# A change to a kernel

A Trainium2 kernel in Tile. Each change is traced through the code before it is run; then its result is given, and at the end why.

## The inputs

From the reference program:

~~~python
D_MODEL = 1024
BATCH = 1
SEQ = 256
DEPTH = 2
GRID_W = 64
CTX_LEN = 256
EPS = 1e-6
ROPE_BASE = 10000.0
Q_BLOCK = 128
F32 = jnp.float32
ML_HEADS = 4
ML_DH = 64
ML_W = ML_HEADS * ML_DH
ML_CHUNK = 128
ML_COLS = 4 * ML_W + 4 * ML_HEADS
MLA_HEADS = 4
MLA_Q_RANK = 192
MLA_KV_RANK = 128
MLA_NOPE = 64
MLA_ROPE = 32
MLA_V = 64
MLA_W = MLA_HEADS * MLA_V
MLA_COLS = MLA_Q_RANK + MLA_KV_RANK + MLA_ROPE
SW_HEADS = 4
SW_KV_HEADS = 2
SW_DH = 64
SW_WINDOW = 128
SW_BLOCK = 128
SW_W = SW_HEADS * SW_DH
SW_COLS = (SW_HEADS + 2 * SW_KV_HEADS) * SW_DH
LRU_W = 256
LRU_BLOCKS = 4
LRU_BW = LRU_W // LRU_BLOCKS
LRU_CONV = 4
LRU_C = 8.0
LRU_COLS = 2 * LRU_W
D_IN = ML_COLS + MLA_COLS + SW_COLS + LRU_COLS
D_MIX = ML_W + MLA_W + SW_W + LRU_W
COL_SPLITS = (ML_COLS, ML_COLS + MLA_COLS, ML_COLS + MLA_COLS + SW_COLS)
D_FF = 2816
N_EXPERTS = 8
TOP_K = 2
D_FF_EXPERT = 3584
kernel_name = 'hybrid_mlstm_mla_swa_rglru_moe_dit'
~~~

The reference program's inputs, by name, type and shape:

~~~text
x: float32 [1, 256, 1024]
c: float32 [1, 1024]
ctx: float32 [1, 256, 1024]
c_ctx: float32 [1024]
ada_w: float32 [2, 1024, 6144]
ada_b: float32 [2, 6144]
norm_mix: float32 [2, 1024]
norm_ffn: float32 [2, 1024]
w_in: float32 [2, 1024, 2416]
w_out: float32 [2, 1024, 1024]
ml_gate_b: float32 [2, 16]
ml_out_norm: float32 [2, 256]
mla_q_norm: float32 [2, 192]
mla_w_uq: float32 [2, 192, 384]
mla_kv_norm: float32 [2, 128]
mla_w_ukv: float32 [2, 128, 512]
mla_q_gain: float32 [2, 96]
mla_k_gain: float32 [2, 96]
sw_q_gain: float32 [2, 64]
sw_k_gain: float32 [2, 64]
sw_sink: float32 [2, 4]
lru_conv_w: float32 [2, 4, 256]
lru_conv_b: float32 [2, 256]
lru_wa: float32 [2, 2, 4, 64, 64]
lru_ba: float32 [2, 2, 256]
lru_wx: float32 [2, 2, 4, 64, 64]
lru_bx: float32 [2, 2, 256]
lru_lam: float32 [2, 2, 256]
ffn_w13: float32 [1, 1024, 5632]
ffn_w2: float32 [1, 2816, 1024]
moe_router: float32 [1, 1024, 8]
moe_router_b: float32 [1, 8]
moe_w13: float32 [1, 8, 1024, 7168]
moe_w2: float32 [1, 8, 3584, 1024]
~~~

## The kernel

This version passes the check below. Parts that the changes do not touch are left out, as marked.

~~~python
from contextlib import ExitStack, contextmanager
from itertools import chain
import numpy as np
import concourse.bass as bass
import concourse.tile as tile
from concourse import mybir
F32 = mybir.dt.float32
F32R = mybir.dt.float32r
I32 = mybir.dt.int32
AF = mybir.ActivationFunctionType
OP = mybir.AluOpType
AX = mybir.AxisListType
PSUM = bass.MemoryType.PSUM
D = 1024
KD = 8
NT = 512
# ... lines 17 to 28 left out
OFF, SPAN = {}, {}
# ... lines 30 to 37 left out
def shape_constants():
    c = np.zeros((128, NCONST), np.float32)
    def put(name, a):
        _, _, o, w = OFF[name]
# ... lines 42 to 51 left out
    rows, cols = pos // 64, pos % 64
    def rope(dim):
        nf = dim // 4
        fr = (np.float32(10000.0) ** (-np.arange(nf, dtype=np.float32) / np.float32(nf))).astype(np.float32)
        cs = np.ones((4, 128, dim), np.float32)
# ... lines 57 to 64 left out
    for n, dim in (("mla", 32), ("swa", 64)):
        cs, sn = rope(dim)
        put(n + "_c", cs)
# ... lines 68 to 79 left out
    put("rev8", np.tile(8 - np.arange(8), (128, 1)))
    put("tri8", np.tile((np.arange(8)[None, :] < np.arange(8)[:, None]).reshape(1, 64), (128, 1)))
    return c
# ... lines 83 to 88 stand in the diff
class Net:
    def __init__(self, tc, I, out, dbg=None, stage=99):
        self.tc, self.nc, self.I, self.out, self.dbg, self.stage = tc, tc.nc, I, out, dbg or {}, stage
        self.es = ExitStack()
        self.cp = self.es.enter_context(tc.tile_pool(name="const", bufs=1))
        self.cst = {}
        self.n = self.nsplit = self.pool_lo = 0
    @contextmanager
    def psum(self, name, **tags):
        with self.tc.tile_pool(name=name, bufs=1, space=PSUM) as self.ps:
            self.banks = tags
            yield
    def dump(self, name, ap, rows=None):
# ... lines 102 to 104 left out
    def C(self, name):
        g, o, _, w = OFF[name]
        return self.cst[g][:, o:o + w]
# ... lines 108 to 111 left out
    def bank(self, tag="A"):
        self.n += 1
        if tag not in self.banks:
# ... lines 115 to 145 stand in the diff
        p0 = self.T2("p0", shape=(16, 128))
        p1 = self.T2("p1", shape=(128, 128))
        p2 = self.T2("p2", shape=(128, 128))
# ... lines 149 to 152 left out
        self.load_consts("base", lambda n, s: cp.tile(list(s), F32, name=n))
        self.ident = self.C("ident")
# ... lines 155 to 157 left out
        nc.scalar.activation(sl, b[:, 0:16], AF.Exp, scale=-1.0)
# ... lines 159 to 187 left out
        self.pc2 = cp.tile([128, 128], F32, name="pc2")
        for src, dst in ((p2, self.pc2), (p1, self.pc1)):
# ... lines 190 to 204 left out
    def load_x(self):
# ... lines 206 to 213 left out
        for k in range(KD):
# ... lines 215 to 217 left out
            if k % 2:
                nc.scalar.activation(self.xT[k], b, AF.Copy)
# ... lines 220 to 227 left out
    def ada_chunk(self, l, n, tag="A"):
        nc = self.nc
        b = self.bank(tag)
# ... lines 231 to 245 stand in the diff
            nc.tensor.matmul(b2[:, 2 * j:2 * j + 2], lhsT=row[:, j * 128:(j + 1) * 128],
                             rhs=self.C("sel4")[0:4], start=True, stop=True)
        nc.vector.tensor_tensor(self.mod[l][:, 4 * n:4 * n + 4, :], b2[:, 0:8].rearrange("p (j s) -> p j s", s=2),
                                self.ada_bias(l, n).to_broadcast([128, 4, 2]), op=OP.add)
    def ada_vec(self, l, n, mk, segs=(0, 1), pool_segs=()):
        nc = self.nc
        acc = mk("adaacc", (128, 2, 512))
        for u in range(2):
            r = mk("adav", (128, 4, 512))
            nc.sync.dma_start(r, self.ada_src(l, n, u))
            for k in range(4):
                for m in segs:
                    sc = self.sl[:, 8 * m + 4 * u + k:8 * m + 4 * u + k + 1]
# ... lines 259 to 283 left out
                nc.tensor.matmul(b, lhsT=self.C("ones"), rhs=acc[:, 0], start=True, stop=True)
# ... lines 285 to 292 left out
    def make_h(self, l, which, mk, segs=(0, 1)):
        nc = self.nc
        c0 = 0 if 0 in segs else 256
        t0 = c0 // 128
        a = self.amod[l, which]
        sh = 24 * which
# ... lines 299 to 306 left out
            nc.tensor.matmul(b[:, t:t + 1], lhsT=self.ssq[:, t * 128:(t + 1) * 128], rhs=self.C("ones")[:, 0:1], start=True, stop=True)
        rc = self.sm(f"rc{l}{which}", (128, 4))
        self.rstd(rc[:, t0:], b[:, t0:4], D)
        rs = self.bank()
# ... lines 311 to 313 left out
        nc.tensor.matmul(rs[:, c0:], lhsT=self.C("ones"), rhs=dg[:, c0:], start=True, stop=True)
        for k in range(KD):
            h = xa[k][:, c0:]
            nc.vector.tensor_tensor(h, h, rs[:, c0:], op=OP.mult)
            for s in segs:
                c, m = SEGS[s], 1 - s
                v = xa[k][:, c]
                nc.scalar.activation(v, v, AF.Identity, bias=self.mod[l][:, sh + k, m:m + 1])
            hh.append(mk(f"hh{k}", F32R))
            hl.append(mk(f"hl{k}", F32R))
            nc.scalar.activation(hh[k][:, c0:], h, AF.Copy)
            nc.vector.tensor_tensor(hl[k][:, c0:], h, hh[k][:, c0:].bitcast(F32), op=OP.subtract)
        return hh, hl
    def square_x(self, k, c0=0):
        nc = self.nc
        if k == 0:
            nc.scalar.activation(self.ssq[:, c0:], self.xT[k][:, c0:], AF.Square)
        else:
            sq = self.wp.tile([128, NT], F32, name="sqx", tag="sqx", bufs=1)
            nc.scalar.activation(sq[:, c0:], self.xT[k][:, c0:], AF.Square)
            nc.vector.tensor_tensor(self.ssq[:, c0:], self.ssq[:, c0:], sq[:, c0:], op=OP.add)
    def mm3(self, out, whi, wlo, hhi, hlo, start, stop):
        t = self.nc.tensor
# ... lines 337 to 343 stand in the diff
        return self.mp.tile(list(shape), F32, name=name, tag="t4", bufs=self.N4)
    def T6(self, name, shape):
        return self.mp.tile(list(shape), F32, name=name, tag="t6", bufs=self.N6)
    def win_unit(self, l, segs, name):
# ... lines 348 to 354 stand in the diff
        hi, lo = w
        bk = self.bank()
        for k in range(KD):
            self.mm3(bk[0:b - a, c0:], hi[:, k, a:b], lo[:, k, a:b], self.hh[k][:, c0:], self.hl[k][:, c0:],
                     k == 0, k == KD - 1)
        return bk
    def proj_N(self, w, t, W):
        hi, lo = w
        bk = self.bank()
        T = self.nc.tensor
        s = slice(t * 128, (t + 1) * 128)
        for k in range(KD):
            T.matmul(bk[:, :W], lhsT=self.hh[k][:, s], rhs=hi[:, k, :], start=(k == 0), stop=False)
            T.matmul(bk[:, :W], lhsT=self.hh[k][:, s], rhs=lo[:, k, :], start=False, stop=False)
            T.matmul(bk[:, :W], lhsT=self.hl[k][:, s], rhs=hi[:, k, :], start=False, stop=(k == KD - 1))
        return bk
    def emit_y(self, i, y, c0):
        nc, mp = self.nc, self.mp
        hi = self.T2(f"yh{i}", F32R)
        lo = self.T2(f"yl{i}", F32R)
# ... lines 375 to 377 left out
    def rstd(self, out, ss, dim):
        V = self.nc.vector
        n = ss.shape[-1]
        x, u = (self.mp.tile([128, n], F32, name=f"nw{i}", tag=f"nw{i}", bufs=2) for i in range(2))
        yi = self.mp.tile([128, n], I32, name="nwi", tag="nwi", bufs=2)
        y = yi.bitcast(F32)
        V.tensor_scalar(x, ss, 1.0 / dim, EPS, op0=OP.mult, op1=OP.add)
        V.tensor_scalar(yi, x.bitcast(I32), 1, None, op0=OP.logical_shift_right)
        V.tensor_scalar(yi, yi, -1.0, 1597463007.0, op0=OP.mult, op1=OP.add)
        for i in range(3):
            V.tensor_tensor(u, y, y, op=OP.mult)
            V.scalar_tensor_tensor(u, u, -0.5, x, op0=OP.mult, op1=OP.mult)
            V.scalar_tensor_tensor(out if i == 2 else y, u, 1.5, y, op0=OP.add, op1=OP.mult)
    def tables(self, l):
        nc, mp = self.nc, self.mp
# ... lines 393 to 406 left out
    def mlstm_gates(self, l, gs):
        nc, mp = self.nc, self.mp
# ... lines 409 to 415 left out
        V = nc.vector
        nc.scalar.activation(lf, bf[0:64], AF.Abs)
        nc.scalar.activation(lf, lf, AF.Exp, scale=-1.0)
        nc.scalar.activation(lf, lf, AF.Ln, bias=1.0)
        V.scalar_tensor_tensor(lf, bf[0:64], 0.0, lf, op0=OP.min, op1=OP.subtract)
        one = self.C("ones")[0:32, 0:1]
# ... lines 422 to 428 left out
        ones = lambda d, s: self.C("ones")[32 * d:32 * d + 32, 0:1].to_broadcast([32, 512 if d == 0 else 256])
# ... lines 430 to 432 left out
        V.tensor_tensor(bb, bb, mm, op=OP.add)
# ... lines 434 to 443 left out
        nc.scalar.activation(self.mrow[0], mm, AF.Copy)
        V.tensor_tensor(self.mrow[1], mm, self.mrow[0].bitcast(F32), op=OP.subtract)
    def mlstm_consts(self):
        nc, mp = self.nc, self.mp
# ... lines 448 to 452 left out
        for d in range(2):
            for i in range(2):
                nc.vector.tensor_copy(self.maskr[:, d, i], self.C("mask_b" if d else "mask_f"))
    def mlstm(self, l, full):
        nc, mp = self.nc, self.mp
        V = nc.vector
        tt = (0, 1, 2, 3) if full else (2, 3)
        nt, t0 = len(tt), tt[0]
        c0 = t0 * 128
# ... lines 462 to 470 stand in the diff
                    b = self.bank("B")
                    sel = self.selr[:, r:r + 1].to_broadcast([64, 128])
                    for i in range(2):
                        nc.tensor.matmul(b[:, c0:], lhsT=sel, rhs=self.mrow[i][:, c0:], start=(i == 0), stop=(i == 1 and not dia))
                    if dia:
                        for c in range(c0, NT, 256):
# ... lines 477 to 511 stand in the diff
            for d in range(2):
                r = 32 * d + h
                nb = self.bank("B")
                nv = nb[:, 0:nt * 65].rearrange("p (t c) -> p t c", c=65)
# ... lines 516 to 522 stand in the diff
                V.tensor_tensor(den, den, self.emcol[:, t0:, r], op=OP.max)
                V.reciprocal(den, den)
                db = den.unsqueeze(2).to_broadcast([128, nt, 64])
                if d == 0:
                    V.tensor_tensor(hs[:, :, h, :], nv[:, :, 0:64], db, op=OP.mult)
                else:
                    tmp = mp.tile([128, nt, 64], F32, name="htmp", tag="htmp", bufs=2)
                    V.tensor_tensor(tmp, nv[:, :, 0:64], db, op=OP.mult)
                    nc.gpsimd.tensor_tensor(hs[:, :, h, :], hs[:, :, h, :], tmp, op=OP.add)
        for i in range(6):
            for j, f in enumerate((decays, products, values)):
                if 0 <= i - j < 4:
                    f(i - j)
            yield
        sq = self.T4("hsq", (128, nt * 4, 64))
        hv = hs.rearrange("p t h c -> p (t h) c")
        nc.scalar.activation(sq, hv, AF.Square)
        ss = mp.tile([128, nt * 4], F32, name="hss")
        V.tensor_reduce(ss, sq, axis=AX.X, op=OP.add)
        self.rstd(ss, ss, 64)
        V.tensor_tensor(hv, hv, ss.unsqueeze(2).to_broadcast([128, nt * 4, 64]), op=OP.mult)
        for c in range(2):
# ... lines 545 to 549 left out
            cs = slice(t0 * 128, NT)
# ... lines 551 to 553 left out
    def items(self, i0, full, heads, sink=None):
        return [dict(i0=i0, h=h, head=hd, t=t, w=256 if t < 2 else 512, sink=sink, last=t == 3)
                for h, hd in enumerate(heads) for t in ((0, 1, 2, 3) if full else (2, 3))]
    def attend(self, items, full):
        nc, mp = self.nc, self.mp
        V = nc.vector
        c0 = 0 if full else 256
        obs = {}
        def scores(q):
            qT, kT, _ = q["head"]
# ... lines 564 to 625 left out
    def mla(self, l, full):
        nc, mp = self.nc, self.mp
        V = nc.vector
        t0 = 0 if full else 2
# ... lines 630 to 632 left out
        rs = self.mla_rs
        vm = self.T4("vm", (128, 4, 4, 64))
        Q = self.T6("Q", (128, nq, 4, 96))
        K = self.T6("K", (128, 4, 4, 96))
# ... lines 637 to 683 left out
        self.rope(kr, kr, ((0, 1, 160),), 0, 8, mp.tile([128, 4, 1, 32], F32, name="krt"))
# ... lines 685 to 689 left out
        for h in range(4):
            qT = self.T2(f"mqT{h}", shape=(96, NT))
            kT = self.T2(f"mkT{h}", shape=(96, NT))
# ... lines 693 to 703 left out
    def swa(self, l, full):
        nc, mp = self.nc, self.mp
        V = nc.vector
        t0 = 0 if full else 2
        X = self.swx
        Xv = X.rearrange("p t h c -> p (t h) c")
        ss = mp.tile([128, 24], F32, name="xss")
        for t in range(4):
            sq = self.T2("xsq", shape=(128, 6, 64))
            nc.scalar.activation(sq, X[:, t], AF.Square)
            V.tensor_reduce(ss[:, 6 * t:6 * t + 6], sq, axis=AX.X, op=OP.add)
        self.rstd(ss, ss, 64)
        V.tensor_tensor(Xv, Xv, ss.unsqueeze(2).to_broadcast([128, 24, 64]), op=OP.mult)
        yield
        for t in (0, 2):
            x = X[:, t:t + 2]
            self.rope(x, x, ((0, 4, 0), (4, 6, 64)), t, 16, self.T4("xtmp", (128, 2, 6, 64)))
        yield
        xt = []
        for j in range(3):
            b = self.bank("A")
            lo = t0 if j < 2 else 0
            for t in range(lo, 4):
                nc.tensor.transpose(b[:, t * 128:(t + 1) * 128], X[:, t, 2 * j:2 * j + 2, :].rearrange("p h c -> p (h c)"),
                                    self.ident)
            if j < 2:
                d = self.T2(f"swT{j}")
                nc.scalar.activation(d[:, lo * 128:], b[:, lo * 128:], AF.Copy, scale=0.125)
                xt.append(d)
                continue
            for kv in range(2):
                d = self.T2(f"swk{kv}")
                p, z = slice(64 * kv, 64 * kv + 64), slice(64 - 64 * kv, 128 - 64 * kv)
                nc.gpsimd.memset(d[z], 0.0)
                nc.scalar.activation(d[p], b[p], AF.Copy)
                xt.append(d)
        heads = []
        for kv in range(2):
            for g in range(2):
                heads.append((xt[g], xt[2 + kv], (lambda s, kv=kv: self.swv[:, s, kv, :])))
        self.todo[4] = self.items(4, full, heads, self.rowp[:, l, 192:196])
        yield
    def lru_params(self, l):
        nc, mp = self.nc, self.mp
# ... lines 748 to 758 left out
        nc.scalar.activation(t, t, AF.Exp, scale=-1.0)
# ... lines 760 to 765 left out
        nc, mp = self.nc, self.mp
        V = nc.vector
# ... lines 768 to 789 left out
    def lru_scan(self, l):
        nc, mp = self.nc, self.mp
        V = nc.vector
        sig, th, self.hsc = self.sig, {}, {}
        cd = [(c, d) for c in range(2) for d in range(2)]
        for c, d in cd:
            t = th[c, d] = self.T2("th")
            nc.scalar.activation(t, sig[c, d, 0], AF.Tanh, scale=self.nsp[:, 4 + 2 * d + c:5 + 2 * d + c])
        for c, d in cd:
            a = sig[c, d, 0]
            nc.scalar.activation(a, a, AF.Exp, scale=self.nsp[:, 2 * d + c:2 * d + c + 1])
            a2 = self.T2("a2")
            nc.scalar.activation(a2, a, AF.Square)
            V.scalar_tensor_tensor(th[c, d], a2, 1.0, th[c, d], op0=OP.add, op1=OP.mult)
        for c, d in cd:
            nc.scalar.activation(th[c, d], th[c, d], AF.Sqrt)
        for c, d in cd:
            a, b = sig[c, d, 0], th[c, d]
            V.tensor_tensor(b, b, sig[c, d, 1], op=OP.mult)
            h = sig[c, d, 1]
            if d == 0:
                V.tensor_tensor_scan(h, a, b, 0.0, op0=OP.mult, op1=OP.add)
            else:
                rv = lambda x, s: x[:, s][:, ::-1]
# ... lines 814 to 826 stand in the diff
        A = nc.scalar.activation
        V = nc.vector
        q0 = 0 if full else 256
        t0 = 0 if full else 2
# ... lines 831 to 833 left out
        T = self.T2
        w = self.win_unit(l, [(0, 1904, 256)], "wU")
        self.uT = []
        for c in range(2):
            b = self.proj_T(w, c * 128, c * 128 + 128)
            u = T(f"uT{c}")
            V.tensor_copy(u, b)
            self.uT.append(u)
        self.lru_gates(l)
        w = self.win_unit(l, [(0, 768, 256)], "wO")
        self.sigo = []
        for c in range(2):
            b = self.proj_T(w, c * 128, c * 128 + 128, q0)
            t = T(f"so{c}")
            A(t[:, q0:], b[:, q0:], AF.Sigmoid)
            self.sigo.append(t)
        self.lru_scan(l)
        w = self.win_unit(l, [(0, 2160, 256)], "wG")
        self.gg = []
        for c in range(2):
            b = self.proj_T(w, c * 128, c * 128 + 128, q0)
            t = T(f"gg{c}")
            A(t[:, q0:], b[:, q0:], AF.Gelu_apprx_tanh)
            self.gg.append(t)
        self.lru_out(full)
        self.tables(l)
        g = nc.gpsimd
        wu = self.T6("wu", (128, 1280))
        self.wukv, self.wuq = wu[:, 0:512], [wu[:, 512:896], wu[:, 896:1280]]
        g.dma_start(self.wukv, self.I["mla_w_ukv"][l])
        g.dma_start(self.wuq[0], self.I["mla_w_uq"][l, 0:128])
        g.dma_start(self.wuq[1][0:64], self.I["mla_w_uq"][l, 128:192])
        w = self.win_unit(l, [(0, 1040, 192), (192, 1360, 32), (224, 1024, 16)], "wA")
        b = self.proj_T(w, 128, 240)
        tb = self.tb = T("tb")
        A(tb[96:112], b[96:112], AF.Identity, bias=self.pc2[96:112, 74 + l:75 + l])
        A(tb[64:96], b[64:96], AF.Copy)
        A(tb[0:64, q0:], b[0:64, q0:], AF.Copy, scale=self.pc2[0:64, 68 + l:69 + l])
        sb = T("sb")
        A(sb[0:64, q0:], b[0:64, q0:], AF.Square)
        b = self.proj_T(w, 0, 128, q0)
# ... lines 875 to 890 stand in the diff
            b = self.proj_T(w, c * 128, c * 128 + 128, q0)
            t = T(f"qT{c}")
            A(t[:, q0:], b[:, q0:], AF.Copy, scale=0.125)
            self.qT.append(t)
        w = self.win_unit(l, [(0, 512, 256)], "wV")
        self.v = self.T4("v", (128, 4, 4, 65))
        nc.gpsimd.memset(self.v[:, :, :, 64:65], 1.0)
        for t in range(4):
# ... lines 899 to 946 stand in the diff
        q0 = 0 if full else 256
        for u in range(4):
            hi, lo = self.weights([128, 8, 256], "wo", self.I["w_out"][l, :, u * 256:(u + 1) * 256].rearrange("(k p) c -> p k c", p=128))
            for j in range(2):
                m = 2 * u + j
                b = self.bank()
                for k in range(KD):
                    s = slice(j * 128, j * 128 + 128)
                    self.mm3(b[:, q0:], hi[:, k, s], lo[:, k, s], self.yh[k][:, q0:], self.yl[k][:, q0:], k == 0, k == KD - 1)
                for sg in ((0, 1) if full else (1,)):
                    c = SEGS[sg]
                    nc.vector.scalar_tensor_tensor(self.xT[m][:, c], b[:, c], self.mod[l][:, 16 + m, 1 - sg:2 - sg],
                                                   self.xT[m][:, c], op0=OP.mult, op1=OP.add)
                self.square_x(m, q0)
    def ffn(self, l, fp, mk, side):
        nc = self.nc
        w13, w2 = self.I["ffn_w13"][0], self.I["ffn_w2"][0]
        for f0, nf in ((0, 8), (8, 8), (16, 6)):
# ... lines 965 to 985 stand in the diff
                    nc.vector.tensor_tensor(lo, u, hi.bitcast(F32), op=OP.subtract)
                    uh.append(hi)
                    ul.append(lo)
                if f0:
                    next(side, None)
# ... lines 991 to 993 left out
            for q in range(4):
                hi, lo = self.weights([128, nf, 256], "w2", w2[f0 * 128:(f0 + nf) * 128, q * 256:(q + 1) * 256]
                                      .rearrange("(k p) c -> p k c", p=128))
                for j in range(2):
                    m = 2 * q + j
                    s = slice(j * 128, j * 128 + 128)
                    b = self.bank()
                    for k in range(nf):
                        self.mm3(b, hi[:, k, s], lo[:, k, s], uh[k], ul[k], k == 0, k == nf - 1)
                    for sg in range(2):
# ... lines 1004 to 1011 left out
        return self.mp.tile(list(shape), dt, name=name, tag="u2", bufs=self.U2)
    def sm(self, name, shape, dt=F32):
        return self.mp.tile(list(shape), dt, name=name)
    def route(self):
        nc = self.nc
        V = nc.vector
# ... lines 1018 to 1061 left out
        ones = self.C("ones")
# ... lines 1063 to 1078 left out
        V.tensor_tensor(r1, cf, ce, op=OP.is_equal)
        V.tensor_tensor(r1, r1, self.C("tri8").rearrange("p (a b) -> p a b", b=8), op=OP.mult)
        V.tensor_tensor(r2, cf, ce, op=OP.is_gt)
        V.tensor_tensor(r1, r1, r2, op=OP.add)
        rank = self.sm("rank", (128, 8))
        V.tensor_reduce(rank, r1, axis=AX.X, op=OP.add)
# ... lines 1085 to 1089 left out
        V.tensor_tensor(r1, ro, ix.unsqueeze(1).to_broadcast([128, 8, 8]), op=OP.mult)
        V.tensor_reduce(pk[:, 0:8], r1, axis=AX.X, op=OP.add)
        V.tensor_tensor(r1, ro, cf, op=OP.mult)
# ... lines 1093 to 1109 left out
    def tokens(self):
# ... lines 1111 to 1121 left out
        bs = []
# ... lines 1123 to 1134 left out
    def gather(self, blocks):
        nc = self.nc
        W = sum(64 if hv else 128 for _, _, hv in blocks)
        G = self.mp.tile([128, 2, 256], F32R, name="G", tag="G", bufs=2)
        o = 0
        res = []
        for r, base, hv in blocks:
# ... lines 1142 to 1147 left out
            for t in range(2):
                src = G[:, t, o:o + n].bitcast(F32)
                if hv:
                    g2 = self.mp.tile([128, 2, 64], F32, name="g2", tag="g2", bufs=2)
                    nc.vector.tensor_copy(g2, src.unsqueeze(1).to_broadcast([128, 2, 64]))
                    src = g2.rearrange("p a b -> p (a b)")
# ... lines 1154 to 1158 left out
        for k in range(KD):
# ... lines 1160 to 1165 left out
            for i, q in enumerate(res):
                src = bv[:, :, q["o"]:q["o"] + q["n"]]
# ... lines 1168 to 1182 left out
    def up(self, blocks, j):
        nc = self.nc
        V = nc.vector
        reg = self.reg[blocks[0]["r"]]
        w13 = self.I["moe_w13"][0]
        bs = {}
        for i, o in enumerate((FE, 0)):
            for bl in blocks:
                bs[id(bl), i] = self.bank()
            for u in range(2):
                hi, lo = self.weights([128, 4, 512], "w13", w13[bass.ds(reg, 1), u * 512:(u + 1) * 512, o + j * 512:o + (j + 1) * 512]
# ... lines 1194 to 1203 left out
        for bl in blocks:
            bg, ba = bs[id(bl), 0], bs[id(bl), 1]
            sg, u = self.S2("sg"), self.S2("u")
# ... lines 1207 to 1218 left out
    def turn(self, blocks):
        nc = self.nc
        for bl in blocks:
# ... lines 1222 to 1226 left out
            if bl["hv"]:
                us = self.S2("us", F32R, (128, 4, 128))
                hi, lo = us[:, :, 0:64], us[:, :, 64:128]
                ut = [us]
            else:
                ut = [self.S2("uh", F32R, (128, 4, 128)), self.S2("ul", F32R, (128, 4, 128))]
                hi, lo = ut
# ... lines 1234 to 1236 left out
    def down(self, blocks, q, st):
        hi, lo = self.weights([128, 2, D], "w2", self.I["moe_w2"][0][bass.ds(self.reg[blocks[0]["r"]], 1), q * 256:(q + 1) * 256, :]
# ... lines 1239 to 1250 left out
        V = nc.vector
# ... lines 1252 to 1267 left out
    def expert(self, blocks):
        st = []
# ... lines 1270 to 1279 left out
    def moe(self):
# ... lines 1281 to 1287 left out
        for _ in big:
# ... lines 1289 to 1299 left out
        with self.tc.If(more > 0):
            for r, base, hv in ((0, 192, True), (1, 128, False), (2, 128, True), (5, 64, True), (6, 64, True)):
                for _ in self.expert(self.gather([(r, base, hv)])):
                    pass
# ... lines 1304 to 1310 left out
    def ffn_h(self, fp):
        return lambda n, dt: fp.tile([128, NT], dt, name=n, tag="t2", bufs=21)
    def run(self):
        tc = self.tc
# ... lines 1315 to 1321 stand in the diff
                self.nc.gpsimd.dma_start(self.g2row, bass.AP(tensor=s.tensor, offset=s.offset + 6 * D + 5 * D, ap=[[0, 128], [1, D]]))
                for n in range(4):
                    self.ada_chunk(0, n)
                self.scale_mod(0, 0)
                self.load_consts("mix", self.sm)
                self.hh, self.hl = self.make_h(0, 0, self.T2)
                self.mixer(0, True, (self.ada_chunk(0, n) for n in range(4, 10)))
                self.ahead = 0
                if "y" in self.dbg:
                    self.dump_y("y")
                self.w_out(0, True)
            self.ahead = 400
            self.scale_mod(0, 1)
            with pool(name="ffn0", bufs=1) as fp, pool(name="ffn0s", bufs=1) as self.mp, self.psum("pffn", A=7, C=1):
                self.hh, self.hl = self.make_h(0, 1, self.ffn_h(fp))
                mk = lambda nm, sh: fp.tile(list(sh), F32, name=nm, tag=nm, bufs=2)
                self.ffn(0, fp, mk, (self.ada_vec(1, n, mk, (0, 1) if n < 4 else (0,)) for n in range(12)))
                self.scale_mod(1, 0)
                self.scale_mod(1, 1, 1)
            with pool(name="mix1", bufs=1) as self.mp, self.psum("pmix1", A=3, B=5):
                self.load_consts("mix", self.sm)
                self.hh, self.hl = self.make_h(1, 0, self.T2)
                self.mixer(1, False)
                if "y1" in self.dbg:
# ... lines 1346 to 1352 stand in the diff
                self.moe()
        self.es.close()
    def dump_y(self, name, c0=0):
        for k in range(8):
            t = self.T2("t")
            self.nc.vector.tensor_tensor(t[:, c0:], self.yh[k][:, c0:].bitcast(F32), self.yl[k][:, c0:].bitcast(F32), op=OP.add)
            self.nc.sync.dma_start(self.dbg[name][k][:, c0:], t[:, c0:])
def kernel(**inputs):
# ... lines 1361 to 1365 left out
    I = {k: nc.dram_tensor(f"in_{k}_dram", a.shape, mybir.dt.from_np(a.dtype), kind="ExternalInput").ap()
         for k, a in arrays.items()}
    out = nc.dram_tensor("out_0_dram", (256, D), F32, kind="ExternalOutput").ap()
    with tile.TileContext(nc) as tc:
        Net(tc, I, out).run()
    r = run_bass_kernel_spmd(nc, [{f"in_{k}_dram": a for k, a in arrays.items()}], core_ids=[0])
    return r.results[0]["out_0_dram"].reshape(1, 256, D)
~~~

## The check

Each version is built for the chip and then run in the instruction-level simulator with its race detector on. The run must end, and the outputs must be finite and agree with the reference within bounds. A version can fail by a data race, a semaphore race, a deadlock, NaN or inf, wrong values, a read of memory that it has not written, or a refusal by the build. The simulator fills memory that was never written with NaN and refuses most reads of bytes that still belong to an earlier tile. Tile gives a tile its slot at its first write; tiles of one tag take their slots in the order in which the code first writes them, while other ready work may be reordered; a deadlock over slots is found when the kernel is built.

## Change 1, to the kernel above

~~~diff
--- before.py
+++ after.py
@@ -83,6 +83,8 @@
 class Parts:
     def __init__(self, tiles, n):
         self.tiles, self.n = tiles, n
+    def run(self, k, n):
+        return self.tiles[k // self.n][:, k % self.n:k % self.n + n]
     def __getitem__(self, ix):
         _, k, *rest = ix
         return self.tiles[k // self.n][(slice(None), k % self.n, *rest)]
@@ -115,31 +117,36 @@
             tag = next(iter(self.banks))
         return self.ps.tile([128, 512], F32, name=f"bank{tag}{self.n}", tag=tag, bufs=self.banks[tag])
     def load_w(self, shape, name, *parts):
-        r = self.wp.tile(shape, F32, name=name, tag="raw", bufs=self.nraw)
-        for d, src in parts:
-            self.nc.sync.dma_start(d(r), src)
-        return r
+        _, K, W = shape
+        n = min(K, self.load // W)
+        rs = []
+        for k in range(0, K, n):
+            m = min(n, K - k)
+            r = self.wp.tile([128, m, W], F32, name=name, tag="raw", bufs=self.nraw)
+            for c, src in parts:
+                self.nc.sync.dma_start(r[:, :, c], src[:, k:k + m])
+            rs.append(r)
+        return Parts(rs, n)
     def split_w(self, raw, shape, name):
-        n = shape[1] // 2
-        sh = [128, n, shape[2]]
+        _, K, W = shape
+        n = min(K, self.piece // W)
         his, los = [], []
         with self.tc.high_priority(offset=self.ahead):
-            for i in range(2):
-                src = raw[:, i * n:(i + 1) * n]
-                hi = self.wp.tile(sh, F32R, name=name + "h", tag="whi", bufs=self.nhl)
-                lo = self.wp.tile(sh, F32R, name=name + "l", tag="wlo", bufs=self.nhl)
-                self.nc.scalar.activation(hi, src, AF.Copy)
+            for k in range(0, K, n):
+                src = raw.run(k, n) if isinstance(raw, Parts) else raw[:, k:k + n]
+                hi = self.wp.tile([128, n, W], F32R, name=name + "h", tag="whi", bufs=self.nhl)
+                lo = self.wp.tile([128, n, W], F32R, name=name + "l", tag="wlo", bufs=self.nhl)
+                nc = self.nc
+                nc.scalar.activation(hi, src, AF.Copy)
                 self.nsplit += 1
-                eng = self.nc.gpsimd if self.pool_lo and self.nsplit % self.pool_lo == 0 else self.nc.vector
+                eng = nc.gpsimd if self.pool_lo and self.nsplit % self.pool_lo == 0 else nc.vector
                 eng.tensor_tensor(lo, src, hi.bitcast(F32), op=OP.subtract)
                 his.append(hi)
                 los.append(lo)
         return Parts(his, n), Parts(los, n)
-    def raw(self, name, shape):
-        return self.wp.tile(list(shape), F32, name=name, tag="raw", bufs=self.nraw)
     def weights(self, shape, name, src):
         with self.tc.high_priority(offset=self.ahead):
-            r = self.load_w(shape, name, (lambda t: t, src))
+            r = self.load_w(shape, name, (slice(None), src))
         return self.split_w(r, shape, name)
     def setup(self):
         nc, cp, I = self.nc, self.cp, self.I
@@ -231,15 +238,12 @@
         for u in range(4):
             r = self.T4("ada", (128, 2, 512))
             nc.sync.dma_start(r, self.I["ada_w"][l, u * 256:(u + 1) * 256, n * 512:(n + 1) * 512].rearrange("(k p) c -> p k c", p=128))
-            hi = self.wp.tile([128, 2, 512], F32R, name="adah", tag="whi", bufs=self.nhl)
-            lo = self.wp.tile([128, 2, 512], F32R, name="adal", tag="wlo", bufs=self.nhl)
-            nc.scalar.activation(hi, r, AF.Copy)
-            nc.vector.tensor_tensor(lo, r, hi.bitcast(F32), op=OP.subtract)
+            hi, lo = self.split_w(r, [128, 2, 512], "ada")
             for k in range(2):
                 for i, w in enumerate((hi, lo)):
                     nc.tensor.matmul(b[0:4], lhsT=self.stat[:, u * 2 + k, :], rhs=w[:, k, :],
                                      start=(u == 0 and k == 0 and i == 0), stop=(u == 3 and k == 1 and i == 1))
-        row = self.wp.tile([4, 512], F32, name="adarow", tag="adat", bufs=1)
+        row = self.T2("adarow", shape=(4, 512))
         nc.scalar.activation(row, b[0:4], AF.Copy)
         b2 = self.bank(tag)
         for j in range(4):
@@ -337,7 +341,7 @@
         t.matmul(out, lhsT=whi, rhs=hhi, start=start, stop=False)
         t.matmul(out, lhsT=whi, rhs=hlo, start=False, stop=False)
         t.matmul(out, lhsT=wlo, rhs=hhi, start=False, stop=stop)
-    N2, N4, N6 = 35, 5, 4
+    N2, N4, N6 = 41, 5, 4
     def T2(self, name, dt=F32, shape=(128, NT)):
         return self.mp.tile(list(shape), dt, name=name, tag="t2", bufs=self.N2)
     def T4(self, name, shape):
@@ -348,7 +352,7 @@
         W = sum(w for _, _, w in segs)
         with self.tc.high_priority(offset=self.ahead):
             r = self.load_w([128, 8, W], name,
-                            *[(lambda t, o=o, w=w: t[:, :, o:o + w],
+                            *[(slice(o, o + w),
                                self.I["w_in"][l, :, c:c + w].rearrange("(k p) c -> p k c", p=128)) for o, c, w in segs])
         return self.split_w(r, [128, 8, W], name)
     def proj_T(self, w, a, b, c0=0):
@@ -462,9 +466,27 @@
         see = [[[t for t in tt if t >= s] for s in range(4)],
                [[t for t in tt if s // 2 < t // 2 or (s // 2 == t // 2 and s >= t)] for s in range(4)]]
         hs = self.T4("hs", (128, nt, 4, 64))
+        place = {}
+        rows = ([(0, 0, 0, 0)], [(0, 1, 1, 0), (0, 3, 3, 3)], [(0, 2, 2, 0), (1, 3, 2, 2)], [(1, 1, 0, 0)],
+                [(1, 0, 0, 0), (1, 2, 2, 1)]) if full else \
+            ([(0, 0, 2, 0), (0, 1, 2, 2)], [(0, 2, 2, 0), (1, 3, 2, 2)], [(1, 0, 2, 0), (1, 1, 2, 2)],
+             [(0, 3, 3, 0), (1, 2, 2, 1)])
+        for i, row in enumerate(rows):
+            for d, s, t, o in row:
+                for u in see[d][s]:
+                    place[d, s, u] = i, o + u - t
         Es = {}
+        def runs(d, s, ts):
+            ts = list(ts)
+            out = []
+            for t in ts:
+                if out and out[-1][1] == t:
+                    out[-1][1] = t + 1
+                else:
+                    out.append([t, t + 1])
+            return [(a, z, *place[d, s, a]) for a, z in out]
         def decays(h):
-            E = Es[h] = [[None] * 4, [None] * 4]
+            E = Es[h] = [self.T2(f"E{i}") for i in range(len(rows))]
             for d in range(2):
                 r = 32 * d + h
                 for dia in range(2):
@@ -477,35 +499,20 @@
                             nc.tensor.matmul(b[:, c:c + 256], lhsT=self.identr, rhs=self.maskr[:, d].rearrange("p i q -> p (i q)"),
                                              start=False, stop=(c == 256))
                     for s in range(4):
-                        runs = []
-                        for t in see[d][s]:
-                            if (t == s) != bool(dia):
-                                continue
-                            if runs and runs[-1][1] == t:
-                                runs[-1][1] = t + 1
-                            else:
-                                runs.append([t, t + 1])
-                        for a, z in runs:
-                            if E[d][s] is None:
-                                E[d][s] = self.T2(f"E{d}")
-                            nc.scalar.activation(E[d][s][:, a * 128:z * 128], b[:, a * 128:z * 128], AF.Exp,
+                        for a, z, i, o in runs(d, s, (t for t in see[d][s] if (t == s) == bool(dia))):
+                            nc.scalar.activation(E[i][:, o * 128:(o + z - a) * 128], b[:, a * 128:z * 128], AF.Exp,
                                                  bias=self.acol[:, s, r:r + 1], scale=-1.0)
         def products(h):
             E = Es[h]
+            hp = slice(64 * (h % 2), 64 * (h % 2) + 64)
             for s in range(4):
                 lo = max(t0, 2 * (s // 2)) * 128
                 st = self.bank("B")
-                nc.tensor.matmul(st[:, lo:], lhsT=self.kT[h][:, s * 128:(s + 1) * 128], rhs=self.qT[h // 2][:, lo:],
+                nc.tensor.matmul(st[:, lo:], lhsT=self.kT[h // 2][hp, s * 128:(s + 1) * 128], rhs=self.qT[h // 2][hp, lo:],
                                  start=True, stop=True)
                 for d in range(2):
-                    runs = []
-                    for t in see[d][s]:
-                        if runs and runs[-1][1] == t:
-                            runs[-1][1] = t + 1
-                        else:
-                            runs.append([t, t + 1])
-                    for a, z in runs:
-                        e = E[d][s][:, a * 128:z * 128]
+                    for a, z, i, o in runs(d, s, see[d][s]):
+                        e = E[i][:, o * 128:(o + z - a) * 128]
                         V.tensor_tensor(e, st[:, a * 128:z * 128], e, op=OP.mult)
         def values(h):
             E = Es[h]
@@ -516,7 +523,8 @@
                 for i, t in enumerate(tt):
                     ss = [s for s in range(4) if t in see[d][s]]
                     for s in ss:
-                        nc.tensor.matmul(nv[:, i, :], lhsT=E[d][s][:, t * 128:(t + 1) * 128], rhs=self.v[:, s, h, :],
+                        j, o = place[d, s, t]
+                        nc.tensor.matmul(nv[:, i, :], lhsT=E[j][:, o * 128:(o + 1) * 128], rhs=self.v[:, s, h, :],
                                          start=(s == ss[0]), stop=(s == ss[-1]))
                 den = mp.tile([128, nt], F32, name="den", tag="den", bufs=4)
                 nc.scalar.activation(den, nv[:, :, 64], AF.Abs)
@@ -814,13 +822,15 @@
                 V.tensor_tensor_scan(rv(h, CT), rv(a, CT), rv(b, CT), 0.0, op0=OP.mult, op1=OP.add)
                 V.tensor_tensor_scan(rv(h, LT), rv(a, LT), rv(b, LT), h[:, 0:1], op0=OP.mult, op1=OP.add)
             self.hsc[c, d] = h
+        for c in range(2):
+            h = self.hsc[c, 0]
+            nc.gpsimd.tensor_tensor(h, h, self.hsc[c, 1], op=OP.add)
     def lru_out(self, full):
         nc = self.nc
         c0 = 0 if full else 256
         cs = slice(c0, NT)
         for c in range(2):
             h = self.hsc[c, 0]
-            nc.gpsimd.tensor_tensor(h[:, cs], h[:, cs], self.hsc[c, 1][:, cs], op=OP.add)
             nc.vector.tensor_tensor(h[:, cs], self.gg[c][:, cs], h[:, cs], op=OP.mult)
     def mixer(self, l, full, side=()):
         nc, mp = self.nc, self.mp
@@ -875,16 +885,21 @@
         self.cqg, sa = T("cqg"), T("sa")
         A(self.cqg[:, q0:], b[:, q0:], AF.Copy, scale=self.pc2[:, 66 + l:67 + l])
         A(sa[:, q0:], b[:, q0:], AF.Square)
+        rs = self.mla_rs = mp.tile([128, 8], F32, name="mrs")
+        one = self.C("ones")[:, 0:1]
+        b = self.bank()
+        for t in range(t0, 4):
+            s = slice(t * 128, (t + 1) * 128)
+            nc.tensor.matmul(b[:, t:t + 1], lhsT=sa[:, s], rhs=one, start=True, stop=False)
+            nc.tensor.matmul(b[:, t:t + 1], lhsT=sb[0:64, s], rhs=one[0:64], start=False, stop=True)
+        self.rstd(rs[:, t0:4], b[:, t0:4], 192)
         w = self.win_unit(l, [(0, 256, 256)], "wK")
         self.kT = []
         for c in range(2):
             b = self.proj_T(w, c * 128, c * 128 + 128)
-            for i in range(2):
-                t = T(f"kT{2 * c + i}")
-                p, z = slice(64 * i, 64 * i + 64), slice(64 - 64 * i, 128 - 64 * i)
-                nc.gpsimd.memset(t[z], 0.0)
-                V.tensor_copy(t[p], b[p])
-                self.kT.append(t)
+            t = T(f"kT{c}")
+            V.tensor_copy(t, b)
+            self.kT.append(t)
         w = self.win_unit(l, [(0, 0, 256)], "wQ")
         self.qT = []
         for c in range(2):
@@ -899,48 +914,41 @@
             b = self.proj_N(w, t, 256)
             V.tensor_copy(self.v[:, t, :, 0:64], b[:, 0:256].rearrange("p (h c) -> p h c", c=64))
         self.mlstm_gates(l, tb)
-        w = self.win_unit(l, [(0, 1232, 128)], "wB")
-        b = self.proj_T(w, 0, 128)
-        self.ckvg, sc = T("ckvg"), T("sc")
-        A(self.ckvg, b, AF.Copy, scale=self.pc2[:, 64 + l:65 + l])
-        A(sc, b, AF.Square)
-        b = self.bank("B")
-        one = self.C("ones")[:, 0:1]
-        for t in range(4):
-            s = slice(t * 128, (t + 1) * 128)
-            if t >= t0:
-                nc.tensor.matmul(b[:, t:t + 1], lhsT=sa[:, s], rhs=one, start=True, stop=False)
-                nc.tensor.matmul(b[:, t:t + 1], lhsT=sb[0:64, s], rhs=one[0:64], start=False, stop=True)
-            nc.tensor.matmul(b[:, 4 + t:5 + t], lhsT=sc[:, s], rhs=one, start=True, stop=True)
-        rs = self.mla_rs = mp.tile([128, 8], F32, name="mrs")
-        self.rstd(rs[:, t0:4], b[:, t0:4], 192)
-        self.rstd(rs[:, 4:8], b[:, 4:8], 128)
-        w = self.win_unit(l, [(0, 1392, 256)], "wSq")
-        self.swx = self.T6("swx", (128, 4, 6, 64))
-        if not full:
-            nc.gpsimd.memset(self.swx[:, 0:2, 0:4, :], 0.0)
-        for t in range(t0, 4):
-            b = self.proj_N(w, t, 256)
-            A(self.swx[:, t, 0:4, :].rearrange("p (g k) c -> p k g c", g=2), b[:, 0:256].rearrange("p (k g c) -> p k g c", k=2, g=2), AF.Copy)
-        w = self.win_unit(l, [(0, 1648, 256)], "wSk")
-        self.swv = self.T2("swv", shape=(128, 4, 2, 64))
-        for t in range(4):
-            b = self.proj_N(w, t, 256)
-            A(self.swx[:, t, 4:6, :], b[:, 0:128].rearrange("p (k c) -> p k c", k=2), AF.Copy)
-            V.tensor_copy(self.swv[:, t], b[:, 128:256].rearrange("p (k c) -> p k c", k=2))
+        def proj():
+            w = self.win_unit(l, [(0, 1232, 128)], "wB")
+            b = self.proj_T(w, 0, 128)
+            self.ckvg, sc = T("ckvg"), T("sc")
+            A(self.ckvg, b, AF.Copy, scale=self.pc2[:, 64 + l:65 + l])
+            A(sc, b, AF.Square)
+            b = self.bank()
+            for t in range(4):
+                nc.tensor.matmul(b[:, t:t + 1], lhsT=sc[:, t * 128:(t + 1) * 128], rhs=one, start=True, stop=True)
+            self.rstd(rs[:, 4:8], b[:, 0:4], 128)
+            yield
+            w = self.win_unit(l, [(0, 1392, 256)], "wSq")
+            self.swx = self.T6("swx", (128, 4, 6, 64))
+            if not full:
+                nc.gpsimd.memset(self.swx[:, 0:2, 0:4, :], 0.0)
+            for t in range(t0, 4):
+                b = self.proj_N(w, t, 256)
+                A(self.swx[:, t, 0:4, :].rearrange("p (g k) c -> p k g c", g=2), b[:, 0:256].rearrange("p (k g c) -> p k g c", k=2, g=2), AF.Copy)
+            yield
+            w = self.win_unit(l, [(0, 1648, 256)], "wSk")
+            self.swv = self.T2("swv", shape=(128, 4, 2, 64))
+            for t in range(4):
+                b = self.proj_N(w, t, 256)
+                A(self.swx[:, t, 4:6, :], b[:, 0:128].rearrange("p (k c) -> p k c", k=2), AF.Copy)
+                V.tensor_copy(self.swv[:, t], b[:, 128:256].rearrange("p (k c) -> p k c", k=2))
+            yield
         self.todo = {}
-        rest = chain(self.mla(l, full), self.swa(l, full))
-        side = iter(side)
-        for _ in self.mlstm(l, full):
-            next(rest, None)
-            next(rest, None)
-            next(side, None)
+        steps = dict(m=self.mlstm(l, full), p=proj(), a=self.mla(l, full), s=self.swa(l, full), x=iter(side))
+        for x in "mpmppamaxmaxmsxsxsxax":
+            next(steps[x], None)
+        for x in "mpasx":
+            for _ in steps[x]:
+                pass
         for c in range(2):
             self.emit_y(6 + c, self.hsc[c, 0], q0)
-        for _ in rest:
-            next(side, None)
-        for _ in side:
-            pass
         self.attend([q for p in zip(self.todo[2], self.todo[4]) for q in p], full)
     def w_out(self, l, full):
         nc = self.nc
@@ -965,21 +973,20 @@
             uh, ul = [], []
             for p in range(nf // 2):
                 c = (f0 + 2 * p) * 128
-                ws = []
+                bs = []
                 for o, n in ((0, "wa"), (D_FF, "wg")):
-                    ws.append(self.weights([128, 8, 256], n, w13[:, o + c:o + c + 256].rearrange("(k p) c -> p k c", p=128)))
-                for j in range(2):
-                    s = slice(j * 128, j * 128 + 128)
-                    bs = []
-                    for hi, lo in ws:
+                    hi, lo = self.weights([128, 8, 256], n, w13[:, o + c:o + c + 256].rearrange("(k p) c -> p k c", p=128))
+                    for j in range(2):
+                        s = slice(j * 128, j * 128 + 128)
                         b = self.bank()
                         for k in range(KD):
                             self.mm3(b, hi[:, k, s], lo[:, k, s], self.hh[k], self.hl[k], k == 0, k == KD - 1)
                         bs.append(b)
+                for j in range(2):
                     sg = fp.tile([128, NT], F32, name="sg", tag="sg", bufs=2)
-                    nc.scalar.activation(sg, bs[1], AF.Silu)
+                    nc.scalar.activation(sg, bs[2 + j], AF.Silu)
                     u = fp.tile([128, NT], F32, name="u", tag="u", bufs=2)
-                    nc.vector.tensor_tensor(u, bs[0], sg, op=OP.mult)
+                    nc.vector.tensor_tensor(u, bs[j], sg, op=OP.mult)
                     hi = fp.tile([128, NT], F32R, name="uh", tag="uT", bufs=18)
                     lo = fp.tile([128, NT], F32R, name="ul", tag="uT", bufs=18)
                     nc.scalar.activation(hi, u, AF.Copy)
@@ -1315,7 +1322,7 @@
         pool = tc.tile_pool
         self.g2row = self.cp.tile([128, D], F32, name="g2row")
         s = self.I["ada_b"]
-        self.nraw, self.nhl, self.ahead = 2, 3, 400
+        self.nraw, self.nhl, self.load, self.piece, self.ahead = 3, 4, 1024, 512, 400
         with pool(name="weights", bufs=1) as self.wp:
             with pool(name="mix0", bufs=1) as self.mp, self.psum("pmix0", A=3, B=5):
                 self.setup()
@@ -1346,7 +1353,7 @@
                     self.dump_y("y1", 256)
                 self.w_out(1, False)
         if self.stage >= 3:
-            self.nraw, self.nhl, self.pool_lo = 4, 4, 6
+            self.nraw, self.nhl, self.load, self.piece, self.pool_lo = 4, 4, 2048, 1024, 6
             with pool(name="wmoe", bufs=1) as self.wp, pool(name="moe", bufs=1) as self.mp, self.psum("pmoe", A=8):
                 self.load_consts("moe", self.sm)
                 self.hh, self.hl = self.make_h(1, 1, self.S2, (1,))
~~~

### Trace

1. Hunks in order.
 - `Parts.run`: slices k..k+n inside one raw tile.
 - `load_w`/`split_w`: tags raw, whi, wlo; pieces set by `self.load`, `self.piece`; `raw` method deleted; columns passed as slices.
 - `ada_chunk`: uses `split_w`; `adarow` moves from tag adat in `wp` to tag t2.
 - `N2` 35 to 41.
 - `mlstm`: E packed into 5 (full) or 4 rows through `place`; `products` contracts 64 partitions of `kT[h // 2]`.
 - `lru_scan`/`lru_out`: the GpSimd add moves earlier and covers all columns.
 - `mixer`: `mrs` earlier; 2 kT tiles instead of 4; `proj()` generator; step string.
 - `ffn`: wa is consumed before wg; four banks per p.
 - `run`: nraw 3, nhl 4, load 1024, piece 512; then 4, 4, 2048, 1024.

2. Can `run` cross a raw tile? W=256: loads of 4 k, pieces of 2; k=0,2,4,6 map to tile 0 at 0:2, 2:4, then tile 1 at 0:2, 2:4. W=240: 1024//240=4 and 512//240=2, the same. W=128: loads of 8, pieces of 4. FFN w2 with nf=6: loads 4 and 2, pieces at k=0,2,4. Ada: W=512, piece 1, raw is a plain tile, so `raw[:, k:k + n]` is taken. MoE w13: load 4, piece 2; w2: load 2, piece 1, the same pieces as before. No piece straddles and `k // n` in `Parts` agrees. The three column slices of wA (0:192, 192:224, 224:240) cover all 240 columns of each raw tile.

3. Is a caller of `raw` or of the lambda form left? The printed callers use `weights` or `win_unit`, both converted. Several bodies are left out; nothing printed calls the old forms.

4. Space. Old raw 2×8 KiB and hi+lo 6×4 KiB make 40 KiB; new raw 3×4 and hi+lo 8×2 make 28 KiB. t2 grows by 6×2 = 12 KiB, and adat (2 KiB) goes. The sum of these tags falls by 2 KiB in mix pools and by 14 KiB in the ffn. In moe, 4×8 raw and 8×4 pieces are as in the old split. No growth.

5. Do four hi slots serve a unit of four pieces? `proj_T` for c=0 and c=1 both read all four; nothing else from the tag is needed before they finish, and banks come from tag A. The next unit's pieces reuse each slot after the c=1 matmuls. In ffn, wa now fills two banks before wg is split, so wa pieces release without any wg. `bs` is wa0, wa1, wg0, wg1; Silu takes `bs[2 + j]` and the product takes `bs[j]`, the same pairs as before. Four of seven banks are held; the next p takes 3 free banks and one that the first Silu frees. No cycle.

6. Does `place` collide? Full: see[0] is {0..3},{1..3},{2,3},{3}; see[1] is {0,2,3},{0..3},{2},{2,3}. Row 0 takes 0..3. Row 1: s=1 at 0..2, s=3 at 3. Row 2: d0 s2 at 0,1 and d1 s3 at 2,3. Row 3: d1 s1 at 0..3. Row 4: d1 s0 at 0,2,3 and d1 s2 (t=2) at 1. All distinct and all eight pairs present. Not full: rows hold pairs at 0,1 and 2,3; row 3 holds d0 s3 at 0 and d1 s2 at 1. Each (d,s,t) has one block.

7. Do `runs` and the readers agree? A run [a,z) starts at `place[d, s, a]`, and offsets rise by one with t, so widths match. d=1, s=1, dia=0 gives t=0 then 2..3 as two runs at 0 and 2; dia=1 gives t=1. `values` reads block `place[d, s, t]`, written by exp and multiplied in `products`. Unwritten columns 2,3 of row 3 in the second layer are never read.

8. Is the 64-row contraction right? `kT[c]` holds heads 2c and 2c+1 on partitions 0..63 and 64..127, as qT does. Both operands use `hp`, starting at 0 or 64, legal row tile starts by the Trainium skill's TensorE page. The old zero half contributed nothing. Its PSUM page warns that different row tiles must not write one bank together: here each `st` is its own bank tile, written by a single matmul, and a slot passes on only after DVE has read it. q columns from q0 are written, and `lo` is at least q0.

9. `mrs`: is `sb` read early? sa and sb are written from q0 just before; t begins at t0. Column t opens, accumulates and closes before column t+1 opens, so clearing the bank's bits loses no open sum. `rs[:, 4:8]` comes in the first `proj` step, before the first `a` step. `b`, `w` are local in `proj`; `one`, `rs` are assigned before it runs.

10. The GpSimd add now touches all 512 columns. Are they written? For d=0 the scan covers h whole. For d=1 `CT` and `LT` are scanned; their definitions are left out, but `h[:, 0:1]` seeding LT and the two 256-column segments fit a cover of all columns. Operands are SBUF tiles, legal for GpSimd.

11. Do the steps respect data order? m p m p p precedes the first a, so ckvg, swx, swv exist. There are 5 m steps in the string; the drain does values(3) and the tail. Six x's match chunks 4..9, needed by `w_out`. `iter(())` ends quietly in layer 1. All generators drain before `attend` reads todo[2] and todo[4].

12. Can t2 deadlock, since hh and hl (16) now live through p3 while E tiles are taken? The strict peak is at swv: 16 + hsc 2 + sigo 2 + cqg 1 + kT 2 + qT 2 + E0, E1 10 + ckvg 1 + swv 1 = 37 of 41. Long-lived t2 tiles in left-out lines would add. The old order bounds them: decays(2) needed 24 E tiles while kT 3, qT 2, hsc 2, sigo 2, swv 1 were held, which is already 34 of 35 if values(0) could not overtake on tag B. That leaves no room for hidden long-lived tiles beyond one under that reading. After p3 sixteen slots return before E2.

13. t4: v, hs, vm hold three of five until mlstm's drain; ada and xtmp pass through the other two. hsq comes after them. t6 order is still wu, swx, K, Q, four slots. Bank tags: ada, proj and mrs use A and release through copies needing nothing later.

14. Ada's F32R pieces [128,1,512] match `src`; `w[:, k, :]` goes through `Parts`. `adarow` on t2 is 4×512, written before its four matmuls. No wrong read.

15. Weighing. No fault is found in indices, space or order. The riskiest new access is E block sharing in `values`, closed by `j, o = place[d, s, t]` being one-to-one; next is t2 pressure with hh/hl kept to p3, closed by the count 37 against `N2` 41. The remaining doubt lies in left-out lines that may hold slots or call the deleted method. The forecast is a pass, with deadlock the next likeliest.

Verdict before the run: it passes the check (chance of passing: 81 in 100).

### Result

The version passed the check.

## Why change 1 passed

A near version deadlocked:

~~~text
DeadlockException: Deadlock detected!
Tile E0_1321 (needed by I-1322, InstActivation from kernel.py::487) is waiting for a slot of tag 't2' of pool 'mix0' (bufs=39); all of that tag's slots are held by E0_1209, E0_1211, E0_1213, E0_1223, E0_1307, E0_1309, E0_1311, E1_1228, E1_1230, E1_1233, E1_1242, ckvg_1280, cqg_823, hh0_529, hh1_536, hh2_543, hh3_550, hh4_557, hh5_564, hh6_571, hh7_578, hl0_530, hl1_537, hl2_544, hl3_551, hl4_558, hl5_565, hl6_572, hl7_579, kT1_898, kT2_926, kT3_929, mr0_1161, mr1_1162, qT0_975, qT1_1002, sg1_697, sg1_715, tb_792.
[cut]
~~~

From that version to this one (the hunks that bear on the fault; 9 others are left out):

~~~diff
--- before.py
+++ after.py
@@ -334,5 +342,5 @@
         t.matmul(out, lhsT=whi, rhs=hlo, start=False, stop=False)
         t.matmul(out, lhsT=wlo, rhs=hhi, start=False, stop=stop)
-    N2, N4, N6 = 39, 5, 4
+    N2, N4, N6 = 41, 5, 4
     def T2(self, name, dt=F32, shape=(128, NT)):
         return self.mp.tile(list(shape), dt, name=name, tag="t2", bufs=self.N2)
@@ -459,7 +467,25 @@
                [[t for t in tt if s // 2 < t // 2 or (s // 2 == t // 2 and s >= t)] for s in range(4)]]
         hs = self.T4("hs", (128, nt, 4, 64))
+        place = {}
+        rows = ([(0, 0, 0, 0)], [(0, 1, 1, 0), (0, 3, 3, 3)], [(0, 2, 2, 0), (1, 3, 2, 2)], [(1, 1, 0, 0)],
+                [(1, 0, 0, 0), (1, 2, 2, 1)]) if full else \
+            ([(0, 0, 2, 0), (0, 1, 2, 2)], [(0, 2, 2, 0), (1, 3, 2, 2)], [(1, 0, 2, 0), (1, 1, 2, 2)],
+             [(0, 3, 3, 0), (1, 2, 2, 1)])
+        for i, row in enumerate(rows):
+            for d, s, t, o in row:
+                for u in see[d][s]:
+                    place[d, s, u] = i, o + u - t
         Es = {}
+        def runs(d, s, ts):
+            ts = list(ts)
+            out = []
+            for t in ts:
+                if out and out[-1][1] == t:
+                    out[-1][1] = t + 1
+                else:
+                    out.append([t, t + 1])
+            return [(a, z, *place[d, s, a]) for a, z in out]
         def decays(h):
-            E = Es[h] = [[None] * 4, [None] * 4]
+            E = Es[h] = [self.T2(f"E{i}") for i in range(len(rows))]
             for d in range(2):
                 r = 32 * d + h
@@ -474,33 +500,18 @@
                                              start=False, stop=(c == 256))
                     for s in range(4):
-                        runs = []
-                        for t in see[d][s]:
-                            if (t == s) != bool(dia):
-                                continue
-                            if runs and runs[-1][1] == t:
-                                runs[-1][1] = t + 1
-                            else:
-                                runs.append([t, t + 1])
-                        for a, z in runs:
-                            if E[d][s] is None:
-                                E[d][s] = self.T2(f"E{d}")
-                            nc.scalar.activation(E[d][s][:, a * 128:z * 128], b[:, a * 128:z * 128], AF.Exp,
+                        for a, z, i, o in runs(d, s, (t for t in see[d][s] if (t == s) == bool(dia))):
+                            nc.scalar.activation(E[i][:, o * 128:(o + z - a) * 128], b[:, a * 128:z * 128], AF.Exp,
                                                  bias=self.acol[:, s, r:r + 1], scale=-1.0)
         def products(h):
             E = Es[h]
+            hp = slice(64 * (h % 2), 64 * (h % 2) + 64)
             for s in range(4):
                 lo = max(t0, 2 * (s // 2)) * 128
                 st = self.bank("B")
-                nc.tensor.matmul(st[:, lo:], lhsT=self.kT[h][:, s * 128:(s + 1) * 128], rhs=self.qT[h // 2][:, lo:],
+                nc.tensor.matmul(st[:, lo:], lhsT=self.kT[h // 2][hp, s * 128:(s + 1) * 128], rhs=self.qT[h // 2][hp, lo:],
                                  start=True, stop=True)
                 for d in range(2):
-                    runs = []
-                    for t in see[d][s]:
-                        if runs and runs[-1][1] == t:
-                            runs[-1][1] = t + 1
-                        else:
-                            runs.append([t, t + 1])
-                    for a, z in runs:
-                        e = E[d][s][:, a * 128:z * 128]
+                    for a, z, i, o in runs(d, s, see[d][s]):
+                        e = E[i][:, o * 128:(o + z - a) * 128]
                         V.tensor_tensor(e, st[:, a * 128:z * 128], e, op=OP.mult)
         def values(h):
@@ -513,5 +524,6 @@
                     ss = [s for s in range(4) if t in see[d][s]]
                     for s in ss:
-                        nc.tensor.matmul(nv[:, i, :], lhsT=E[d][s][:, t * 128:(t + 1) * 128], rhs=self.v[:, s, h, :],
+                        j, o = place[d, s, t]
+                        nc.tensor.matmul(nv[:, i, :], lhsT=E[j][:, o * 128:(o + 1) * 128], rhs=self.v[:, s, h, :],
                                          start=(s == ss[0]), stop=(s == ss[-1]))
                 den = mp.tile([128, nt], F32, name="den", tag="den", bufs=4)
@@ -839,4 +851,20 @@
             self.uT.append(u)
         self.lru_gates(l)
+        w = self.win_unit(l, [(0, 768, 256)], "wO")
+        self.sigo = []
+        for c in range(2):
+            b = self.proj_T(w, c * 128, c * 128 + 128, q0)
+            t = T(f"so{c}")
+            A(t[:, q0:], b[:, q0:], AF.Sigmoid)
+            self.sigo.append(t)
+        self.lru_scan(l)
+        w = self.win_unit(l, [(0, 2160, 256)], "wG")
+        self.gg = []
+        for c in range(2):
+            b = self.proj_T(w, c * 128, c * 128 + 128, q0)
+            t = T(f"gg{c}")
+            A(t[:, q0:], b[:, q0:], AF.Gelu_apprx_tanh)
+            self.gg.append(t)
+        self.lru_out(full)
         self.tables(l)
         g = nc.gpsimd
@@ -870,10 +898,7 @@
         for c in range(2):
             b = self.proj_T(w, c * 128, c * 128 + 128)
-            for i in range(2):
-                t = T(f"kT{2 * c + i}")
-                p, z = slice(64 * i, 64 * i + 64), slice(64 - 64 * i, 128 - 64 * i)
-                nc.gpsimd.memset(t[z], 0.0)
-                V.tensor_copy(t[p], b[p])
-                self.kT.append(t)
+            t = T(f"kT{c}")
+            V.tensor_copy(t, b)
+            self.kT.append(t)
         w = self.win_unit(l, [(0, 0, 256)], "wQ")
         self.qT = []
@@ -917,24 +941,7 @@
                 V.tensor_copy(self.swv[:, t], b[:, 128:256].rearrange("p (k c) -> p k c", k=2))
             yield
-            w = self.win_unit(l, [(0, 768, 256)], "wO")
-            self.sigo = []
-            for c in range(2):
-                b = self.proj_T(w, c * 128, c * 128 + 128, q0)
-                t = T(f"so{c}")
-                A(t[:, q0:], b[:, q0:], AF.Sigmoid)
-                self.sigo.append(t)
-            yield
-            w = self.win_unit(l, [(0, 2160, 256)], "wG")
-            self.gg = []
-            for c in range(2):
-                b = self.proj_T(w, c * 128, c * 128 + 128, q0)
-                t = T(f"gg{c}")
-                A(t[:, q0:], b[:, q0:], AF.Gelu_apprx_tanh)
-                self.gg.append(t)
-            self.lru_out(full)
-            yield
         self.todo = {}
         steps = dict(m=self.mlstm(l, full), p=proj(), a=self.mla(l, full), s=self.swa(l, full), x=iter(side))
-        for x in "mpmpmpamaxpmapmsxsxsxax":
+        for x in "mpmppamaxmaxmsxsxsxax":
             next(steps[x], None)
         for x in "mpasx":
~~~

The place nearest to breaking is tag `t2`. Tile gives slots at first write, in code order within a tag. hh and hl (16) now stay held until `proj`'s last step, while two heads of E tiles are taken.

The near version stopped there. Its 39 slots held 16 hh/hl, `mr0`, `mr1`, `tb`, `cqg`, `ckvg`, two qT, three kT, two `sg1`, and 11 E: eight of head 0 and three of head 1. `E0_1321` needed a fortieth slot. Finishing that head would have needed 16 E, 44 slots in all. The projections that release hh and hl write later `t2` tiles, queued behind E; `values(0)` likely waits for "B" banks behind `decays(2)`.

This version writes `E = Es[h] = [self.T2(f"E{i}") for i in range(len(rows))]`, five per head, with two kT tiles and `N2` 41. After two heads the count is 16 + hsc 2 + sigo 2 + cqg 1 + kT 2 + qT 2 + tb 1 + mr 2 + ckvg 1 + E 10 = 39, and `swv` makes 40. The last `p` then frees 16 before `decays(2)`. Packing is sound because `place` gives every (d, s, t) its own block. The diff also moves `"wO"` and `"wG"` out of `proj`, ahead of the E tiles. In the near version's step string the last `p` came after the fifth `m`, so hh and hl stayed held past every `decays`. Each of these four differences alone: not run. The old kernel ran every `win_unit` before `mlstm`, so hh and hl were free by then.

On a chip. No chip run of this version is shown, and a pass in the simulator leaves that open.

The trace in hindsight. The forecast was right. Step 12 decided it, naming the right tag and moment, but its sum is short.

Step 12, "37 of 41": it omits `tb`, printed as `tb = self.tb = T("tb")`, and `mr0`, `mr1`, which the near message shows on `t2`; the sum is 40. Step 15 repeats the 37. Step 11, "needed by `w_out`": `w_out` reads only `self.mod[l][:, 16 + m, 1 - sg:2 - sg]`, which is chunks 4 and 5; chunks 6 to 9 serve the later normalisation. All six are drained in `mixer`, so nothing turned on it. Step 12, "That leaves no room for hidden long-lived tiles": `mr0` and `mr1` are such tiles (`tb` is printed), so its bound, which rested on a conditional, proves nothing.

Steps 3 and 10 rested on left-out lines: other callers of `raw`, and `CT` and `LT`. The pass settles both for the simulator, and the slot doubt too. The block counts of step 6, the space sums of step 4 and the step counts of step 11 hold on recount.

To carry over. When work is interleaved so that input tiles stay live longer, list every live tile of the shared tag at the tightest first write, including small-named ones such as `tb`, and compare with `bufs`. Then check that whatever frees a slot does not itself queue behind the waiting write.
